# A change to a kernel

A Trainium2 kernel in raw Bass. Each change is traced through the code before it is run; then its result is given, and at the end why.

## The inputs

From the reference program:

~~~python
D_MODEL = 1024
BATCH = 1
SEQ = 128
DEPTH = 2
DEC_BATCH = 1
DEC_SEQ = 128
PAST_LEN = 128
GRID_W = 64
D_CONV = 512
N_HEADS = 8
HEAD_DIM = 64
V_DIM = 2 * HEAD_DIM
ATTN_W = N_HEADS * V_DIM
AXIS_DIM = HEAD_DIM // 2
ROPE_BASE = 10000.0
Q_BLOCK = 128
D_FF = 2816
N_EXPERTS = 8
TOP_K = 2
D_FF_EXPERT = 1408
N_DENSE = (DEPTH + 1) // 2
N_MOE = DEPTH // 2
ALPHA = (2 * DEPTH) ** 0.25
BETA = (8 * DEPTH) ** -0.25
LN_EPS = 1e-5
D_IN = 3 * D_CONV + 3 * ATTN_W + 2 * D_MODEL
IN_SPLITS = [D_CONV, 2 * D_CONV, 3 * D_CONV, 3 * D_CONV + ATTN_W, 3 * D_CONV + 2 * ATTN_W,
             3 * D_CONV + 3 * ATTN_W, 3 * D_CONV + 3 * ATTN_W + D_MODEL]
kernel_name = 'hybrid_diffusion_conv_diffattn_step'
_drawn_inputs = setup_inputs
def setup_inputs(seed: int = 0) -> dict:
    key = jax.random.key(seed)
    ks = iter(jax.random.split(key, 40))
    def nrm(shape, scale):
        return jax.random.normal(next(ks), shape, jnp.float32) * scale
    d = D_MODEL
    return {
        'x_prompt': nrm((BATCH, SEQ, d), 1.0),
        'x_sample': nrm((DEC_BATCH, DEC_SEQ, d), 1.0),
        'cache_k': nrm((DEC_BATCH, DEPTH, N_HEADS, PAST_LEN, V_DIM), 1.0),
        'cache_v': nrm((DEC_BATCH, DEPTH, N_HEADS, PAST_LEN, V_DIM), 1.0),
        'c': nrm((DEC_BATCH, d), 1.0),
        'c_ctx': nrm((d,), 1.0),
        'ln_in_g': 1.0 + nrm((d,), 0.02),
        'ln_in_b': nrm((d,), 0.02),
        'ada_w': nrm((DEPTH, d, 6 * d), 0.5 * d ** -0.5),
        'ada_b': nrm((DEPTH, 6 * d), 0.02),
        'w_in': nrm((DEPTH, d, D_IN), d ** -0.5),
        'conv_w': nrm((DEPTH, 3, D_CONV), 0.5),
        'conv_b': nrm((DEPTH, D_CONV), 0.02),
        'w_conv_out': nrm((DEPTH, D_CONV, d), D_CONV ** -0.5),
        'lam_q1': nrm((DEPTH, HEAD_DIM), 0.1),
        'lam_k1': nrm((DEPTH, HEAD_DIM), 0.1),
        'lam_q2': nrm((DEPTH, HEAD_DIM), 0.1),
        'lam_k2': nrm((DEPTH, HEAD_DIM), 0.1),
        'subln_g': 1.0 + nrm((DEPTH, V_DIM), 0.02),
        'w_attn_out': nrm((DEPTH, ATTN_W, d), ATTN_W ** -0.5),
        'w_out': nrm((DEPTH, d, d), BETA * d ** -0.5),
        'ln1_g': 1.0 + nrm((DEPTH, d), 0.02),
        'ln1_b': nrm((DEPTH, d), 0.02),
        'ln2_g': 1.0 + nrm((DEPTH, d), 0.02),
        'ln2_b': nrm((DEPTH, d), 0.02),
        'ffn_w_gate': nrm((N_DENSE, d, D_FF), d ** -0.5),
        'ffn_w_up': nrm((N_DENSE, d, D_FF), d ** -0.5),
        'ffn_w_down': nrm((N_DENSE, D_FF, d), BETA * D_FF ** -0.5),
        'moe_router': nrm((N_MOE, d, N_EXPERTS), d ** -0.5),
        'moe_w_gate': nrm((N_MOE, N_EXPERTS, d, D_FF_EXPERT), d ** -0.5),
        'moe_w_up': nrm((N_MOE, N_EXPERTS, d, D_FF_EXPERT), d ** -0.5),
        'moe_w_down': nrm((N_MOE, N_EXPERTS, D_FF_EXPERT, d), BETA * D_FF_EXPERT ** -0.5),
    }
def setup_inputs(seed=0):
    import zlib
    import numpy as np
    out = dict(_drawn_inputs(seed))
    spreads = {}
    factors = {'ln_in_b': 2.677,
     'conv_b': 31.312,
     'lam_q1': 7.013,
     'lam_k1': 8.0,
     'lam_q2': 6.765,
     'lam_k2': 8.0,
     'subln_g': 39.687,
     'ln_in_g': 2.774}
    for name, (base, spread) in spreads.items():
        noise = np.random.default_rng([zlib.crc32(name.encode()), seed]).standard_normal(out[name].shape)
        drawn = base * np.exp(spread * noise) if base else spread * noise
        out[name] = __import__('jax').numpy.asarray(drawn.astype(out[name].dtype))
    for name, factor in factors.items():
        out[name] = (out[name] * factor).astype(out[name].dtype)
    return out
~~~

## The kernel

This version passes the check below. Parts that the changes do not touch are left out, as marked.

~~~python
import math
from contextlib import ExitStack
import concourse.bass as bass
from concourse import mybir
F32 = mybir.dt.float32
F32R = mybir.dt.float32r
ALU = mybir.AluOpType
ACT = mybir.ActivationFunctionType
AX_X = mybir.AxisListType.X
P = 128
D = 1024
KD = D // P
T = 128
G = 2
DEPTH = 2
# ... lines 16 to 23 left out
DENSE_PARTS = 2816 // FF
COL = 512
D_IN = 6656
IN_BLOCKS = D_IN // COL
ADA_BLOCKS = 6 * D // COL
QUAD = 4
QUADS = DEPTH * ADA_BLOCKS // QUAD
WIDE = (COL, COL, FF - 2 * COL)
ALPHA = (2 * DEPTH) ** 0.25
EPS = 1e-5
SCALE = HD ** -0.5
SLOTS = 3
PARTS = 4
UNIT = 1024
DOWN = [(0, 4), (4, 8), (8, 11)]
# ... lines 39 to 45 stand in the diff
V_LN = V_CW + V_LAYER * DEPTH
N_VEC = 5 * DEPTH + 8 + 1
def program(nc, a, out):
    with ExitStack() as ctx:
        def sb(name, shape, dt=F32):
# ... lines 51 to 53 left out
        raw = sb("raw", [P, SLOTS, PARTS * UNIT])
        w_hi = sb("w_hi", [P, PARTS, UNIT], F32R)
        w_lo = sb("w_lo", [P, PARTS, UNIT], F32R)
        xT_hi = sb("xT_hi", [P, KD, G, T], F32R)
        xT_lo = sb("xT_lo", [P, KD, G, T], F32R)
# ... lines 59 to 76 left out
        st = sb("st", [P, G, 2, 6])
        mv = sb("mv", [P, G, 2])
        sd = sb("sd", [P, G + 1])
        rstd = sb("rstd", [P, G])
        nmr = sb("nmr", [P, G])
# ... lines 82 to 89 left out
        eps_c = sb("eps_c", [P, 1])
        r_raw = sb("r_raw", [P, KD, NE])
        r_hi = sb("r_hi", [P, KD, 66], F32R)
        r_lo = sb("r_lo", [P, KD, 66], F32R)
# ... lines 94 to 97 left out
        before = sb("before", [P, P])
# ... lines 99 to 109 left out
        bank = [ctx.enter_context(nc.psum_tensor(f"bank{i}", [P, COL], F32)) for i in range(8)]
# ... lines 111 to 114 left out
        xhat = flat[:, B_V * 1024:(B_V + 2) * 1024].rearrange("p (g d) -> p g d", g=G)
        modulated = flat[:, B_Q * 1024:(B_Q + 2) * 1024].rearrange("p (g k t) -> p g k t", g=G, k=KD)
        gate_bc = [[flat[:, b * 1024:(b + 1) * 1024] for b in bs] for bs in ((B_K, B_K + 1), (B_U, B_GATTN + 1))]
# ... lines 118 to 131 left out
        ln_gb = [flat[:, b * 1024:(b + 2) * 1024].rearrange("p (w d) -> p w d", w=2) for b in (B_GCONV, 0, 0, 0, 0)]
# ... lines 133 to 154 left out
        raw_in = [[sem(f"raw_in{i}_{u}") for u in range(2)] for i in range(SLOTS)]
        hi_done = sem("hi_done")
        lo_done = sem("lo_done")
# ... lines 158 to 161 left out
        ld_c, ld_cache, ld_ln = sem("ld_c"), sem("ld_cache"), sem("ld_ln")
# ... lines 163 to 168 left out
        stats_ok, std_ok, nmr_ok, xhat_ok, x_ok = (sem(n) for n in ("stats_ok", "std_ok", "nmr_ok", "xhat_ok", "x_ok"))
        group_out = sem("group_out")
        ada_cols, ada_kept, coef_ok = sem("ada_cols"), sem("ada_kept"), sem("coef_ok")
        xhat_t, mod_act, mod_dve, mod_hi, mod_ok = (sem(n) for n in ("xhat_t", "mod_act", "mod_dve", "mod_hi", "mod_ok"))
# ... lines 173 to 175 left out
        idled = sem("idled")
# ... lines 177 to 190 left out
        rows_zero, x_sent, x_in, gx_t, gx_hi, gx_ok = (sem(n) for n in ("rows_zero", "x_sent", "x_in", "gx_t", "gx_hi", "gx_ok"))
        y_ok, y_sent, y_kept, y_gated = (sem(n) for n in ("y_ok", "y_sent", "y_kept", "y_gated"))
        y_in = [[sem(f"y_in{i}_{g}") for g in range(G)] for i in range(2)]
        r_zero, r_parts, r_mm, r_row, r_col, r_max, r_exp = (
            sem(n) for n in ("r_zero", "r_parts", "r_mm", "r_row", "r_col", "r_max", "r_exp"))
        Q_LAYER = (IN_BLOCKS + 5) // SLOTS
        Q_EXPERT = PER_EXPERT // SLOTS
        turn0 = [0, Q_LAYER + DENSE_PARTS * Q_EXPERT]
# ... lines 199 to 239 left out
        def ring(q, s, half):
            if isinstance(q, int) and q * SLOTS + s < N_FIXED:
                return seat(place["weights", q * SLOTS + s, half])
            return s, half, q + (RAW0 + 1)
        FULL = (COL, 4)
        KINDS = [(n, 4) for n in WIDE for _ in range(2)] + [(COL, k1 - k0) for k0, k1 in DOWN]
        def cut(kind, unit):
            n, chunks = kind
            first = 2 if chunks > 2 else 1
            return (0, first * n) if unit % 2 == 0 else (first * n, (chunks - first) * n)
# ... lines 250 to 253 left out
        def multiplied(eng, q, s, unit=PARTS - 1):
            eng.wait_ge(parts_free, q * (PARTS * SLOTS) + (PARTS * s + unit + 1 + PARTS))
        block = ctx.enter_context(nc.Block())
        @block.sync
        def _(sp):
            def free(i):
                if i >= 2 * SLOTS:
                    kind, n, half = stream[i - 2 * SLOTS]
                    if kind == "ada":
                        sp.wait_ge(ada_sum, 2 * n + half + 1)
                    else:
                        sp.wait_ge(lo_done, PARTS * n + 2 * half + 2)
# ... lines 266 to 289 left out
            def expert(q, w, others, others_at=SLOTS):
                for j in range(PER_EXPERT):
                    if j == others_at:
                        others()
                    for half in range(2):
                        s = j % SLOTS
                        sp.wait_ge(lo_done, (q + (j // SLOTS - 1)) * (PARTS * SLOTS) + (PARTS * s + 2 * half + 2))
# ... lines 297 to 302 left out
            for i, (kind, n, half) in enumerate(stream):
                free(i)
                r, part, _ = seat(i)
# ... lines 306 to 310 left out
            def first_rows():
                sp.wait_ge(x_sent, 16 * 2 * G)
                sp.wait_ge(gx_t, 1)
                x_load(1)
            def one(p, e):
                def between():
                    y_store(p - 1, y_sent)
                    sp.wait_ge(gx_t, p + 1)
# ... lines 319 to 327 left out
            for g in range(G):
                for half in range(2):
                    sp.wait_ge(x_ok, 2 * DEPTH + 2 * g + half + 1)
                    sp.dma_start(out[g][0][:, half * COL:(half + 1) * COL], x[:, g, half * COL:(half + 1) * COL]).then_inc(stored, 16)
            sp.wait_ge(kv_kept, 64 * DEPTH)
            sp.wait_ge(stored, 16 * 2 * G)
        @block.gpsimd
        def _(pool):
            n_self = [0]
            def then(ins):
                n_self[0] += 1
                ins.then_inc(pool_s, 1)
                pool.wait_ge(pool_s, n_self[0])
# ... lines 341 to 345 left out
            pool.sem_inc(ident_ok, 1)
# ... lines 347 to 351 left out
            pool.sem_inc(const_ok, 1)
# ... lines 353 to 356 left out
            pool.dma_start(bias_rows[0:DEPTH * 6 * KD, :], a["ada_b"].rearrange("l (n p) -> (l n) p", p=P)).then_inc(ld_vec, 16)
# ... lines 358 to 363 left out
            for n, (g, b) in enumerate(((a["ln_in_g"], a["ln_in_b"]), (a["ln1_g"][0], a["ln1_b"][0]),
                                        (a["ln2_g"][0], a["ln2_b"][0]), (a["ln1_g"][1], a["ln1_b"][1]))):
                vec(V_LN + n * 16, g, KD)
                vec(V_LN + n * 16 + KD, b, KD)
# ... lines 368 to 372 left out
            then(pool.affine_select(out=before[:, :], in_=all_ones[:, :], compare_op=ALU.is_gt, fill=0.0, base=0,
                                    pattern=[[1, P]], channel_multiplier=-1))
            then(pool.memset(pad[:, :, :], 0.0))
            pool.sem_inc(const_ok, 1)
# ... lines 377 to 392 stand in the diff
                pool.dma_start(ln_gb[n][:, 0, :], g.unsqueeze(0).to_broadcast([P, D])).then_inc(ld_ln, 16)
                pool.dma_start(ln_gb[n][:, 1, :], b.unsqueeze(0).to_broadcast([P, D])).then_inc(ld_ln, 16)
# ... lines 395 to 401 stand in the diff
            for l in range(DEPTH):
                if l:
                    pool.wait_ge(j_sq, JOBS * l)
                for i, name in enumerate(("lam_q1", "lam_k1", "lam_q2", "lam_k2")):
# ... lines 406 to 411 left out
                make_x(2 * l)
# ... lines 413 to 420 left out
                pool.dma_start(gate_rows[2 * l:2 * l + 2].rearrange("n g (k d) -> k n g d", d=P),
                               ada_rows[0:KD, 0, :].rearrange("k (n g d) -> k n g d", n=2, d=P)).then_inc(gate_kept, 16)
                pool.wait_ge(gate_kept, 16 * (l + 1))
                pool.wait_ge(kv_kept, 64 * (l + 1))
                for n in (2 * l, 2 * l + 1):
                    if n % 2:
                        pool.wait_ge(merged, 2 * l + 2)
# ... lines 428 to 435 stand in the diff
                    then(pool.memset(x_slot, 0.0))
                    for i in range(PASSES + 1):
                        pool.dma_start(x_rows[i * P:(i + 1) * P, :], x_slot).then_inc(rows_zero, 16)
# ... lines 439 to 453 stand in the diff
                for i in range(2):
                    pool.indirect_dma_start(best_y[i][:, g, :], None, y_rows,
                                            bass.IndirectOffsetOnAxis(ap=row_no[:, i, g:g + 1], axis=0)).then_inc(y_in[i][g], 16)
        @block.scalar
        def _(act):
            act_n = [0]
            def then(ins):
                act_n[0] += 1
                ins.then_inc(act_s, 1)
                act.wait_ge(act_s, act_n[0])
            def hi(q, s, units=range(PARTS), kind=FULL):
                for unit in units:
                    at, n = cut(kind, unit)
                    r, half, turn = ring(q, s, unit // 2)
                    if unit % 2 == 0:
                        act.wait_ge(raw_in[r][half], turn * 16)
                    act.wait_ge(parts_free, q * (PARTS * SLOTS) + (PARTS * s + unit + 1))
                    at += half * 2 * UNIT
                    nc.scalar.activation(w_hi[:, unit, 0:n], raw[:, r, at:at + n], ACT.Copy).then_inc(hi_done, 1)
            def ln_std(n, g):
                act.wait_ge(stats_ok, G * n + g + 1)
                nc.scalar.activation(sd[:, g:g + 1], mv[:, g, 1:2], ACT.Sqrt, bias=eps_c[:, 0:1]).then_inc(std_ok, 1)
            def ln_scale(n, g):
# ... lines 477 to 513 stand in the diff
                    act.wait_ge(ada_kept, i - 1)
                nc.scalar.activation(ada_rows[:, i % 2, :], bank[ADA][:, :], ACT.Copy).then_inc(ada_out, 1)
            def gates_in_rows(l):
                act.wait_ge(gate_t, l + 1)
                nc.scalar.activation(ada_rows[0:KD, 0, :], bank[0][0:KD, :], ACT.Copy).then_inc(gate_row, 1)
            def expert(q, ec, last):
                for j in range(PER_EXPERT):
                    nq, ns, n = q + (j + 1) // SLOTS, (j + 1) % SLOTS, (KINDS + [FULL])[j + 1]
                    ahead = j < PER_EXPERT - 1 or not last
                    if ahead:
                        hi(nq, ns, (0, 1), n)
# ... lines 525 to 541 left out
            def gathered(p):
                for i in range(2):
                    act.wait_ge(gx_t, p + 1)
                    nc.scalar.activation(xT_hi[:, 4 * i:4 * i + 4, 0, :], four(bank[i]), ACT.Copy).then_inc(gx_hi, 1)
            def one_pass(q, p, last):
                for j in range(PER_EXPERT):
                    nq, ns, n = q + (j + 1) // SLOTS, (j + 1) % SLOTS, (KINDS + [FULL])[j + 1]
                    ahead = j < PER_EXPERT - 1 or not last
                    if j in (3, 5, 7):
# ... lines 551 to 553 left out
                        nc.scalar.activation(hT_hi[:, k0:k1, 0, :], bank[4 + c % 2][:, 0:(k1 - k0) * T].rearrange("p (k t) -> p k t", t=T),
                                             ACT.Copy).then_inc(hT_hi_ok, 1)
# ... lines 556 to 563 left out
                    if j == 8:
# ... lines 565 to 569 left out
                        nc.scalar.activation(y_slot[:, 0:COL], bank[6][:, :], ACT.Copy).then_inc(y_ok, 1)
# ... lines 571 to 577 left out
                    if j == 8:
                        multiplied(act, q + j // SLOTS, j % SLOTS)
                        nc.scalar.activation(y_slot[:, COL:2 * COL], bank[7][:, :], ACT.Copy).then_inc(y_ok, 1)
                    if j in (0, 2, 4):
                        c, n = j // 2, WIDE[j // 2]
                        multiplied(act, q + j // SLOTS, j % SLOTS)
                        nc.scalar.activation(h[:, 0, c * COL:c * COL + n], bank[c % 2][:, 0:n], ACT.Silu).then_inc(g_silu, 1)
            act.wait_ge(c_zero, 1)
            act.dma_start(c_rows[0:KD, :], a["c_ctx"].rearrange("(n p) -> n p", p=P)).then_inc(ld_c, 16)
            act.dma_start(c_rows[KD:2 * KD, :], a["c"][0].rearrange("(n p) -> n p", p=P)).then_inc(ld_c, 16)
            act.wait_ge(c_t, 1)
            nc.scalar.activation(cond[:, :, :], bank[7][:, 0:2 * KD].rearrange("p (g k) -> p g k", g=G), ACT.Silu).then_inc(silu_ok, 1)
            act.wait_ge(silu_ok, 1)
            act.wait_ge(cond_zero, 1)
            at = G * (QUAD - 1)
            nc.scalar.activation(cond_st[:, :, at:at + G], cond[:, :, :].rearrange("p g k -> p k g"), ACT.Copy).then_inc(silu_ok, 1)
# ... lines 594 to 598 left out
            ada_copy(0)
            for l in range(DEPTH):
                q0 = turn0[l]
                if l == 0:
# ... lines 603 to 613 stand in the diff
                    if b < B_GCONV:
                        if b == B_V:
                            act.wait_ge(x_ok, 2 * l + 1)
                        nc.scalar.activation(blk(b, 0), banks[0][:, :], ACT.Copy).then_inc(in_out0, 1)
# ... lines 618 to 620 left out
                def conv_part(c):
                    act.wait_ge(conv_f, KC * l + c + 1)
                    nc.scalar.activation(hT_hi[:, c, :, :], conv_res(c), ACT.Copy).then_inc(conv_hi, 1)
                def qk_kept(j):
# ... lines 625 to 628 left out
                    nc.scalar.activation(qkT[:, j % 2, 0:n], bank[QK][:, 0:n], ACT.Copy).then_inc(j_qkT, 1)
                def exponentials(j):
# ... lines 631 to 634 left out
                    for i in range(2):
                        ins = nc.scalar.activation(e_buf[:, j % 2, i, 0:n], scores(i)[:, 0:n], ACT.Exp,
                                                   bias=nmx[:, j % 2, i:i + 1], scale=SCALE,
# ... lines 638 to 644 left out
                def heads_std(half):
                    act.wait_ge(j_sq, JOBS * l + JOBS // 2 * (half + 1))
                    at = slice(JOBS // 2 * half, JOBS // 2 * (half + 1))
                    nc.scalar.activation(osd[:, at], osq[:, at], ACT.Sqrt, bias=eps_c[:, 0:1], scale=1.0 / VD).then_inc(osd_ok, 1)
                def heads_turned(some):
                    for i in some:
                        act.wait_ge(oT_t, 4 * l + i + 1)
                        k0 = 4 - 4 * (i // 2)
                        nc.scalar.activation(hT_hi[:, k0:k0 + 4, i % 2, :], four(bank[i]), ACT.Copy,
                                             scale=sublng[:, l:l + 1]).then_inc(oT_hi, 1)
# ... lines 655 to 659 left out
                for tick in range(1, TICKS + 1):
                    pos, unit = divmod(tick - 1, PARTS)
                    if l == 0 and tick == 2:
                        act.wait_ge(ld_small, 32)
                        act.wait_ge(r_zero, 1)
                        act.wait_ge(idled, 1)
                        nc.scalar.activation(r_hi[:, :, 0:NE], r_raw[:, :, :], ACT.Copy).then_inc(r_parts, 1)
# ... lines 667 to 707 left out
                else:
                    act.wait_ge(slot_mm, 1)
                    nc.scalar.activation(slot_no, bank[3][:, P:2 * P], ACT.Copy).then_inc(slot_ok, 1)
# ... lines 711 to 716 left out
                    act.sem_inc(y_sent, 16)
                    for i, picked in enumerate((sel_half, gx_t)):
                        act.wait_ge(picked, 1)
                        nc.scalar.activation(xT_hi[:, 4 * i:4 * i + 4, 0, :], four(bank[i]), ACT.Copy).then_inc(gx_hi, 1)
# ... lines 721 to 730 left out
        def _(dve):
            dve_n = [0]
            V = nc.vector
            def then(ins):
                dve_n[0] += 1
                ins.then_inc(dve_s, 1)
                dve.wait_ge(dve_s, dve_n[0])
            def lo(q, s, units=range(PARTS), kind=FULL):
                for unit in units:
                    at, n = cut(kind, unit)
                    r, half, _ = ring(q, s, unit // 2)
                    dve.wait_ge(hi_done, q * (PARTS * SLOTS) + (PARTS * s + unit + 1))
                    at += half * 2 * UNIT
                    V.tensor_tensor(w_lo[:, unit, 0:n], raw[:, r, at:at + n], w_hi[:, unit, 0:n].bitcast(F32),
                                    ALU.subtract).then_inc(lo_done, 1)
            def statistics(g):
                for half in range(2):
                    ins = V.bn_stats(st[:, g, half, :], x[:, g, half * COL:(half + 1) * COL])
                then(ins)
                V.bn_aggr(mv[:, g, :], st[:, g, :, :].rearrange("p a b -> p (a b)")).then_inc(stats_ok, 1)
            def scales(n, g):
                dve.wait_ge(std_ok, G * n + g + 1)
# ... lines 753 to 810 stand in the diff
                    ahead = j < PER_EXPERT - 1 or not last
                    if ahead:
                        lo(nq, ns, (0, 1), n)
                    if j in (2, 4, 6):
# ... lines 815 to 817 left out
                        for g in range(G):
                            ins = V.tensor_tensor(hT_lo[:, k0:k1, g, :],
                                                  bank[2 + g][:, 0:(k1 - k0) * T].rearrange("p (k t) -> p k t", t=T),
                                                  hT_hi[:, k0:k1, g, :].bitcast(F32), ALU.subtract)
# ... lines 822 to 832 left out
            def route():
# ... lines 834 to 851 left out
                dve.sem_inc(mask_ok, 1)
                then(V.tensor_tensor(rs[:, 2, :], rs[:, 1, :], rs[:, 0, :], ALU.subtract))
                dve.sem_inc(r_max, 1)
# ... lines 855 to 867 left out
            def places():
# ... lines 869 to 888 left out
                V.tensor_scalar(row_no[:, :, :], row_f[:, :, :], float(NE * P), None, ALU.add).then_inc(rows_ok, 1)
# ... lines 890 to 897 left out
                dve.sem_inc(plan_ok, 1)
                then(V.tensor_scalar(off[:, 0:1], plan_f[:, 0:1], -float(P), float(NE * P + 1), ALU.mult, ALU.add))
                then(V.tensor_scalar(last_rel[:, :, :], row_f[:, :, :], off[:, 0:1], None, ALU.add))
            def gathered(p):
                for i in range(2):
                    dve.wait_ge(gx_hi, p * 2 + (i + 1))
                    V.tensor_tensor(xT_lo[:, 4 * i:4 * i + 4, 0, :], four(bank[i]),
                                    xT_hi[:, 4 * i:4 * i + 4, 0, :].bitcast(F32), ALU.subtract).then_inc(gx_ok, 1)
            def back_selected():
# ... lines 907 to 912 left out
                V.tensor_tensor(last_sel, last_terms[:, 0], last_terms[:, 1], ALU.add).then_inc(back_sel, 1)
            def one_pass(q, p, last):
                for j in range(PER_EXPERT):
                    nq, ns, n = q + (j + 1) // SLOTS, (j + 1) % SLOTS, (KINDS + [FULL])[j + 1]
                    ahead = j < PER_EXPERT - 1 or not last
                    if j in (3, 5, 7):
# ... lines 919 to 921 left out
                        V.tensor_tensor(hT_lo[:, k0:k1, 0, :], bank[4 + c % 2][:, 0:(k1 - k0) * T].rearrange("p (k t) -> p k t", t=T),
                                        hT_hi[:, k0:k1, 0, :].bitcast(F32), ALU.subtract).then_inc(hT_ok, 1)
# ... lines 924 to 937 left out
            def expert_residual_norm(n):
                dve.wait_ge(gate_in[n % 2], 16 * G * (n // 2 + 1))
                dve.wait_ge(x_ok, n + 1)
                for g in range(G):
                    dve.wait_ge(y_in[1][g], 16)
                    dve.wait_ge(y_gated, g + 1)
                    V.scalar_tensor_tensor(out=best_y[0][:, g, :], in0=best_y[1][:, g, :], scalar=rs[:, 4, g:g + 1],
                                           in1=best_y[0][:, g, :], op0=ALU.mult, op1=ALU.add).then_inc(rows_summed, 1)
                for g in range(G):
                    for half in range(2):
                        dve.wait_ge(back_mm, 2 * g + half + 1)
                        at = slice(half * COL, (half + 1) * COL)
# ... lines 950 to 954 left out
                dve.wait_ge(ld_ln, 32 * (2 * DEPTH + 1))
                for g in range(G):
# ... lines 957 to 960 left out
                    for half in range(2):
                        at = slice(half * COL, (half + 1) * COL)
                        V.scalar_tensor_tensor(out=x[:, g, at], in0=x[:, g, at], scalar=rstd[:, g:g + 1], in1=ln_gb[2 * DEPTH][:, 1, at],
                                               op0=ALU.mult, op1=ALU.add).then_inc(x_ok, 1)
# ... lines 965 to 977 left out
            def rotate_sums(b):
                x1, x2, t4, _, _ = rotated(b)
# ... lines 980 to 984 left out
            V.memset(r_lo[:, :, :].bitcast(F32), 0.0).then_inc(r_zero, 1)
            def ada_keep(i, cols):
                v = 2 * (i % 3)
                bias = biasT[:, 16 * i:16 * (i + 1)].rearrange("p (b c) -> p b c", b=QUAD).unsqueeze(3).to_broadcast([P, QUAD, 4, G])
                then(V.tensor_tensor(adaT[:, i // 3, v:v + 2, :, :].rearrange("p v (h c) g -> p (v h) c g", h=2),
                                     cols.rearrange("p (c b g) -> p b c g", b=QUAD, g=G), bias, ALU.add))
                dve.sem_inc(ada_kept, 1)
# ... lines 992 to 998 left out
            def coefficients(n):
                l, i, ln = n // 2, n % 2, V_LN + n * 2 * KD
                ln_g = vecT[:, ln:ln + KD].unsqueeze(2).to_broadcast([P, KD, G])
                ln_b = vecT[:, ln + KD:ln + 2 * KD].unsqueeze(2).to_broadcast([P, KD, G])
                V.scalar_tensor_tensor(out=modA[:, n], in0=adaT[:, l, 3 * i + 1], scalar=1.0, in1=ln_g, op0=ALU.add, op1=ALU.mult)
                then(V.scalar_tensor_tensor(out=modB[:, n], in0=adaT[:, l, 3 * i + 1], scalar=1.0, in1=ln_b, op0=ALU.add,
                                            op1=ALU.mult))
                then(V.tensor_tensor(modB[:, n], modB[:, n], adaT[:, l, 3 * i], ALU.add))
                dve.sem_inc(coef_ok, 1)
            coefficients(0)
            for l in range(DEPTH):
                q0 = turn0[l]
# ... lines 1011 to 1026 stand in the diff
                    if b == B_V:
                        dve.wait_ge(x_ok, 2 * l + 1)
                    V.tensor_copy(blk(b, 1), in_banks(pos)[1][:, :]).then_inc(in_out1, 1)
                def conv(c):
                    dve.wait_ge(conv_t, KC * l + c + 1)
                    w = [vecT[:, V_CW + V_LAYER * l + 4 * i + c:V_CW + V_LAYER * l + 4 * i + c + 1] for i in range(3)]
                    bias = vecT[:, V_CB + V_LAYER * l + c:V_CB + V_LAYER * l + c + 1]
                    t = bank[ADA][:, :].rearrange("p (w g t) -> p w g t", w=2, g=G)
                    then(V.tensor_copy(pad[:, :, 1:T + 1], t[:, 1]))
                    then(V.tensor_scalar(cv[:, :, :], pad[:, :, 0:T], w[0], bias, ALU.mult, ALU.add))
# ... lines 1037 to 1050 left out
                def heads_scaled(half):
                    at = slice(JOBS // 2 * half, JOBS // 2 * (half + 1))
# ... lines 1053 to 1055 left out
                    V.tensor_tensor(o, o, ors[:, at].unsqueeze(2).to_broadcast([P, 8, VD]), ALU.mult).then_inc(on_ok, 1)
                def heads_rests(some):
                    for i in some:
                        dve.wait_ge(oT_hi, 4 * l + i + 1)
                        k0 = 4 - 4 * (i // 2)
                        at = (slice(None), slice(k0, k0 + 4), i % 2, slice(None))
                        V.scalar_tensor_tensor(out=hT_lo[at], in0=four(bank[i]), scalar=sublng[:, l:l + 1],
                                               in1=hT_hi[at].bitcast(F32), op0=ALU.mult, op1=ALU.subtract).then_inc(oT_ok, 1)
# ... lines 1064 to 1070 left out
                def difference(j):
# ... lines 1072 to 1076 left out
                    V.scalar_tensor_tensor(out=p_buf[:, y, 0:n], in0=e_buf[:, y, 1, 0:n], scalar=rsum[:, r, 1:2],
                                           in1=e_buf[:, y, 0, 0:n], op0=ALU.mult, op1=ALU.add).then_inc(j_p, 1)
# ... lines 1079 to 1084 left out
                for tick in range(1, TICKS + 1):
                    pos, unit = divmod(tick - 1, PARTS)
                    if tick == 3:
# ... lines 1088 to 1093 left out
                        for i in range(2):
                            ins = V.tensor_tensor_reduce(out=lamv[:, 2 * i, :], in0=lamv[:, 2 * i, :], in1=lamv[:, 2 * i + 1, :],
                                                         scale=1.0, scalar=0.0, op0=ALU.mult, op1=ALU.add,
# ... lines 1097 to 1120 left out
                    if unit == 3 and pos - 1 in ROTATED:
                        rotate_sums(ORDER_IN[pos - 1])
                        dve.sem_inc(roped, 1)
                    if tick == GCU_AT:
# ... lines 1125 to 1127 left out
                        dve.sem_inc(gcu_ok, 1)
# ... lines 1129 to 1154 left out
                def merged_rests(some):
                    for i in some:
                        dve.wait_ge(m_hi, 4 * l + i + 1)
                        at = (slice(None), slice(4 * (i // 2), 4 * (i // 2) + 4), i % 2, slice(None))
                        V.tensor_tensor(xT_lo[at], four(bank[i]), xT_hi[at].bitcast(F32), ALU.subtract).then_inc(m_ok, 1)
                lo(q0 + 1, 1, (0,))
                merge(0)
                lo(q0 + 1, 1, (1,))
                merged_rests((0, 1))
                lo(q0 + 1, 1, (2,))
                merge(1)
                lo(q0 + 1, 1, (3,))
                lo(q0 + 1, 2, (0, 1))
                merged_rests((2, 3))
                lo(q0 + 1, 2, (2, 3))
                q0 += 2
# ... lines 1171 to 1182 stand in the diff
                    gathered(0)
                    lo(q0, 0, (2, 3))
                    gates()
                    one_pass(q0, 0, False)
# ... lines 1187 to 1192 left out
        def _(pe):
            def mm3(o, hi, lo, wh, wl, start, stop):
                pe.matmul(o, hi, wh, start=start, stop=False)
                pe.matmul(o, lo, wh, start=False, stop=False)
                return pe.matmul(o, hi, wl, start=False, stop=stop)
            def unit_ready(q, s, unit):
# ... lines 1199 to 1208 stand in the diff
                            unit_ready(q, 0, unit)
                        for k in range(2):
                            kk = 2 * unit + k
                            ins = mm3(o, xT_hi[:, kk, g, :], xT_lo[:, kk, g, :], part(w_hi, unit, k, n),
                                      part(w_lo, unit, k, n), kk == 0, kk == KD - 1)
# ... lines 1214 to 1239 left out
            def rows_by_group(q, s, lhs_hi, lhs_lo, k0, k1):
                first = cut((1, k1 - k0), 0)[1]
                for g in range(G):
                    for unit in range(PARTS):
# ... lines 1244 to 1246 left out
                        for k in range(c0, c1):
                            ins = mm3(ACC[g][unit // 2][:, :], lhs_hi[:, k, g, :], lhs_lo[:, k, g, :],
                                      part(w_hi, unit, k - c0, COL), part(w_lo, unit, k - c0, COL), False, k == k1 - 1)
                        if g == G - 1:
                            ins.then_inc(parts_free, 1)
# ... lines 1252 to 1267 stand in the diff
                    for g in range(G):
                        ins = pe.matmul(bank[0][0:KD, (G * i + g) * P:(G * i + g + 1) * P], adaT[:, l, 2 + 3 * i, :, g], ident[:, :],
                                        start=True, stop=True)
                ins.then_inc(gate_t, 1)
            def expert(q, ec, start, last, norm):
# ... lines 1273 to 1309 left out
            def gather(p):
# ... lines 1311 to 1313 left out
                ins.then_inc(gx_t, 1)
# ... lines 1315 to 1355 left out
            pe.sem_inc(parts_free, PARTS)
# ... lines 1357 to 1360 left out
            def ada_half(h):
# ... lines 1362 to 1366 left out
                at = G * (QUAD - 1 - v)
# ... lines 1368 to 1383 left out
            for g in range(G):
                transpose_xhat(0, g)
            for n in range(6, 8):
                ada_half(n)
# ... lines 1388 to 1400 stand in the diff
                        pe.wait_ge(ada_out, quads(l)[-1] + 1)
                    else:
                        pe.wait_ge(conv_f, KC * l + c)
                    for i, b in enumerate((B_GB, B_GC)):
                        for g in range(G):
                            ins = pe.transpose(bank[ADA][:, (2 * i + g) * T:(2 * i + g + 1) * T],
                                               work[:, b, g * COL + c * P:g * COL + (c + 1) * P], ident[:, :])
# ... lines 1408 to 1514 left out
                for unit in rows(q0 + 1, 1, ACC, xT_hi, xT_lo, 0, 4, True, False):
                    if unit == 1:
                        turn_merged((2, 3))
                pe.wait_ge(m_ok, 4 * l + 4)
# ... lines 1519 to 1530 stand in the diff
                    for e in range(DENSE_PARTS):
# ... lines 1532 to 1545 stand in the diff
                        pe.matmul(bank[2][0:66, 0:G * T], r_lo[:, k, :], x_hi, start=False, stop=False)
                        ins = pe.matmul(bank[2][0:66, 0:G * T], r_hi[:, k, :], x_lo, start=False, stop=k == KD - 1)
                    ins.then_inc(r_mm, 1)
                    pe.wait_ge(r_row, 1)
# ... lines 1550 to 1571 left out
                    ins.then_inc(gx_t, 1)
# ... lines 1573 to 1614 left out
~~~

## The check

Each version is built for the chip and then run in the instruction-level simulator with its race detector on. The run must end, and the outputs must be finite and agree with the reference within bounds. A version can fail by a data race, a semaphore race, a deadlock, NaN or inf, wrong values, a read of memory that it has not written, or a refusal by the build. The simulator fills memory that was never written with NaN and refuses most reads of bytes that still belong to an earlier tile.

## Change 1, to the kernel above

~~~diff
--- before.py
+++ after.py
@@ -39,7 +39,7 @@
 CHUNKS = len(DOWN)
 PER_EXPERT = 2 * CHUNKS + len(DOWN)
 JOBS = HEADS * G
-IDLE_BEFORE, IDLE_BEHIND = 8, 16
+IDLE = 8
 PASSES = NE + 3
 B_GB, B_GC, B_U, B_Q, B_K, B_V, B_GCONV, B_GATTN = 0, 1, 2, 3, 5, 7, 9, 11
 V_CW, V_CB, V_SG, V_LAYER = 0, 12, 16, 17
@@ -377,16 +377,6 @@
             pool.wait_ge(ada_sum, 2 * QUAD)
             pool.dma_start(rope[:, :, :], a["rope"]).then_inc(ld_small, 16)
             pool.dma_start(r_raw[:, :, :], a["moe_router"][0].rearrange("(k p) e -> p k e", p=P)).then_inc(ld_small, 16)
-            def rests(q, s, kind=FULL):
-                pool.wait_ge(lo_done, q * (PARTS * SLOTS) + PARTS * s)
-                for unit in range(PARTS):
-                    at, n = cut(kind, unit)
-                    r, half, _ = ring(q, s, unit // 2)
-                    pool.wait_ge(hi_done, q * (PARTS * SLOTS) + (PARTS * s + unit + 1))
-                    at += half * 2 * UNIT
-                    pool.tensor_tensor(w_lo[:, unit, 0:n], raw[:, r, at:at + n], w_hi[:, unit, 0:n].bitcast(F32),
-                                       ALU.subtract)\
-                        .then_inc(lo_done, 1)
             def load_ln(n):
                 g, b = [(a["ln_in_g"], a["ln_in_b"]), (a["ln1_g"][0], a["ln1_b"][0]), (a["ln2_g"][0], a["ln2_b"][0]),
                         (a["ln1_g"][1], a["ln1_b"][1]), (a["ln2_g"][1], a["ln2_b"][1])][n]
@@ -395,7 +385,7 @@
             def make_x(n):
                 pool.wait_ge(ld_ln, 32 * (n + 1))
                 for g in range(G):
-                    pool.wait_ge(xhat_ok, G * n + g + 1)
+                    pool.wait_ge(xhat_ok, 2 * (G * n + g + 1))
                     then(pool.tensor_tensor(x[:, g, :], xhat[:, g, :], ln_gb[n][:, 0, :], ALU.mult))
                     then(pool.tensor_tensor(x[:, g, :], x[:, g, :], ln_gb[n][:, 1, :], ALU.add))
                 pool.sem_inc(x_ok, 1)
@@ -428,8 +418,6 @@
                     for g in range(G):
                         pool.dma_start(gate_bc[n % 2][g], gate_rows[n, g:g + 1, :].to_broadcast([P, D])).then_inc(gate_in[n % 2], 16)
                 if l == 0:
-                    pool.wait_ge(nmr_ok, G + 1)
-                    rests(turn0[l] + Q_LAYER, 0)
                     pool.wait_ge(h_ok, 1)
                     make_x(1)
                     load_ln(2)
@@ -439,15 +427,19 @@
                     for p in range(NE - 1, PASSES):
                         pool.dma_start(y_rows[p * P:(p + 1) * P, :], x_slot).then_inc(rows_zero, 16)
                     pool.wait_ge(rows_zero, 16 * (PASSES + 1 + PASSES - (NE - 1)))
-                    pool.wait_ge(nmr_ok, G * 2 + 1)
-                    rests(turn0[1], 0)
             pool.wait_ge(rows_ok, 1)
             for g in range(G):
                 pool.wait_ge(xt_ok, 2 * g + 2)
                 for i in range(2):
                     pool.indirect_dma_start(x_rows, bass.IndirectOffsetOnAxis(ap=row_no[:, i, g:g + 1], axis=0),
                                             tokens[:, g, :], None).then_inc(x_sent, 16)
-            make_x(3)
+            pool.wait_ge(ld_ln, 32 * 2 * DEPTH)
+            for i in range(2 * G):
+                pool.wait_ge(gx_t, i + 2)
+                g = i // 2
+                then(pool.tensor_tensor(x[:, g, :], x[:, g, :] if i % 2 else xhat[:, g, :], ln_gb[3][:, i % 2, :],
+                                        ALU.add if i % 2 else ALU.mult))
+            pool.sem_inc(x_ok, 1)
             load_ln(4)
             pool.wait_ge(y_kept, 16)
             for g in range(G):
@@ -477,37 +469,44 @@
                 act.wait_ge(nmr_ok, G * n + g + 1)
                 if n % 2 == 1:
                     act.wait_ge(kv_kept, 64 * (n // 2 + 1))
-                nc.scalar.activation(xhat[:, g, :], x[:, g, :], ACT.Identity, bias=nmr[:, g:g + 1], scale=rstd[:, g:g + 1])\
-                    .then_inc(xhat_ok, 1)
+                for half in range(2):
+                    at = slice(half * COL, (half + 1) * COL)
+                    nc.scalar.activation(xhat[:, g, at], x[:, g, at], ACT.Identity, bias=nmr[:, g:g + 1], scale=rstd[:, g:g + 1])\
+                        .then_inc(xhat_ok, 1)
             def modulate(n, g):
-                act.wait_ge(xhat_t, G * n + g + 1)
+                act.wait_ge(xhat_t, 2 * (G * n + g) + 1)
                 for k in range(4):
                     ins = nc.scalar.activation(modulated[:, g, k, :], bank[4 * g][:, k * T:(k + 1) * T], ACT.Identity,
                                                bias=modB[:, n, k, g:g + 1], scale=modA[:, n, k, g:g + 1])
                 ins.then_inc(mod_act, 1)
-            def modulated_hi(n, g):
+            def modulated_hi(n, g, half):
                 act.wait_ge(mod_act, G * n + g + 1)
-                act.wait_ge(mod_dve, G * n + g + 1)
-                nc.scalar.activation(xT_hi[:, :, g, :], modulated[:, g, :, :], ACT.Copy).then_inc(mod_hi, 1)
+                if half:
+                    act.wait_ge(mod_dve, G * n + g + 1)
+                at = slice(4 * half, 4 * half + 4)
+                nc.scalar.activation(xT_hi[:, at, g, :], modulated[:, g, at, :], ACT.Copy).then_inc(mod_hi, 1)
             def to_next(n, q):
-                hi(q, 0, (0, 1))
+                if n % 2:
+                    nc.scalar.activation(sd[:, G:G + 1], eps_c[:, 0:1], ACT.Sqrt)
+                hi(q, 0, (0,))
                 ln_std(n, 0)
                 ln_scale(n, 0)
-                if n < 2 * DEPTH - 1:
-                    hi(q, 0, (2,))
                 act.wait_ge(coef_ok, n + 1)
                 modulate(n, 0)
                 if n < 2 * DEPTH - 1:
-                    modulated_hi(n, 0)
-                    hi(q, 0, (3,))
+                    for half in range(2):
+                        modulated_hi(n, 0, half)
+                    hi(q, 0, (1, 2, 3))
                 ln_std(n, 1)
                 ln_scale(n, 1)
                 if n == 2 * DEPTH - 1:
-                    modulated_hi(n, 0)
+                    for half in range(2):
+                        modulated_hi(n, 0, half)
                 modulate(n, 1)
-                modulated_hi(n, 1)
+                for half in range(2):
+                    modulated_hi(n, 1, half)
                 if n == 2 * DEPTH - 1:
-                    hi(q, 0, (2, 3))
+                    hi(q, 0, (1, 2, 3))
             def ada_copy(i):
                 act.wait_ge(ada_sum, 2 * QUAD * (i + 1))
                 if i >= 2:
@@ -603,11 +602,13 @@
                     hi(0, 0, (0,))
                     act.wait_ge(coef_ok, 1)
                     modulate(0, 0)
-                    modulated_hi(0, 0)
+                    for half in range(2):
+                        modulated_hi(0, 0, half)
                     hi(0, 0, (1, 2))
                     modulate(0, 1)
                     hi(0, 0, (3,))
-                    modulated_hi(0, 1)
+                    for half in range(2):
+                        modulated_hi(0, 1, half)
                 def evacuated(pos):
                     b, banks = ORDER_IN[pos], in_banks(pos)
                     multiplied(act, *slot(l, pos))
@@ -753,58 +754,73 @@
                 then(V.reciprocal(rstd[:, g:g + 1], sd[:, g:g + 1]))
                 V.scalar_tensor_tensor(out=nmr[:, g:g + 1], in0=mv[:, g, 0:1], scalar=-1.0, in1=rstd[:, g:g + 1],
                                        op0=ALU.mult, op1=ALU.mult).then_inc(nmr_ok, 1)
-            def rests_by_pool(q, s):
-                dve.wait_ge(lo_done, q * (PARTS * SLOTS) + (PARTS * s + PARTS))
             def layer_norm(n):
                 for g in range(G):
                     statistics(g)
                 for g in range(G):
                     scales(n, g)
             def modulate(n, g):
-                dve.wait_ge(xhat_t, G * n + g + 1)
+                dve.wait_ge(xhat_t, 2 * (G * n + g + 1))
                 for k in range(4, KD):
                     ins = V.tensor_scalar(modulated[:, g, k, :], bank[4 * g + 1][:, (k - 4) * T:(k - 3) * T],
                                           modA[:, n, k, g:g + 1], modB[:, n, k, g:g + 1], ALU.mult, ALU.add)
                 ins.then_inc(mod_dve, 1)
-            def modulated_rests(n, g):
-                dve.wait_ge(mod_hi, G * n + g + 1)
-                V.tensor_tensor(xT_lo[:, :, g, :], modulated[:, g, :, :], xT_hi[:, :, g, :].bitcast(F32), ALU.subtract)\
+            def modulated_rests(n, g, half):
+                dve.wait_ge(mod_hi, 2 * (G * n + g) + half + 1)
+                at = slice(4 * half, 4 * half + 4)
+                V.tensor_tensor(xT_lo[:, at, g, :], modulated[:, g, at, :], xT_hi[:, at, g, :].bitcast(F32), ALU.subtract)\
                     .then_inc(mod_ok, 1)
             def residual_norm(n, q):
                 dve.wait_ge(gate_in[n % 2], 16 * G * (n // 2 + 1))
+                dve.wait_ge(x_ok, n + 1)
                 def gated(g, half):
                     bc = gate_bc[n % 2][g][:, half * COL:(half + 1) * COL]
-                    return V.tensor_tensor(bc, bank[4 + 2 * g + half][:, :], bc, ALU.mult)
-                def add(g):
-                    then(V.scalar_tensor_tensor(out=x[:, g, :], in0=x[:, g, :], scalar=ALPHA, in1=gate_bc[n % 2][g],
+                    then(V.tensor_tensor(bc, bank[4 + 2 * g + half][:, :], bc, ALU.mult))
+                def added(g, half):
+                    at = slice(half * COL, (half + 1) * COL)
+                    then(V.scalar_tensor_tensor(out=x[:, g, at], in0=x[:, g, at], scalar=ALPHA, in1=gate_bc[n % 2][g][:, at],
                                                 op0=ALU.mult, op1=ALU.add))
-                dve.wait_ge(group_out, 2 * n + 1)
-                gated(0, 0)
-                dve.wait_ge(group_out, 2 * n + 2)
-                then(gated(0, 1))
-                dve.wait_ge(x_ok, n + 1)
-                add(0)
-                statistics(0)
+                def half_statistics(g, half):
+                    then(V.bn_stats(st[:, g, half, :], x[:, g, half * COL:(half + 1) * COL]))
+                    if half:
+                        V.bn_aggr(mv[:, g, :], st[:, g, :, :].rearrange("p a b -> p (a b)")).then_inc(stats_ok, 1)
+                for half in range(2):
+                    dve.wait_ge(group_out, 2 * n + half + 1)
+                    gated(0, half)
+                    added(0, half)
+                    half_statistics(0, half)
+                scales(n + 1, 0)
+                if n < 2 * DEPTH - 2:
+                    lo(q + 1, 0, (0,))
                 multiplied(dve, q, 2, 1)
                 gated(1, 0)
-                scales(n + 1, 0)
-                multiplied(dve, q, 2)
-                then(gated(1, 1))
-                add(1)
+                added(1, 0)
+                half_statistics(1, 0)
                 if n < 2 * DEPTH - 2:
                     modulate(n + 1, 0)
-                    modulated_rests(n + 1, 0)
-                    statistics(1)
+                    multiplied(dve, q, 2)
+                    gated(1, 1)
+                    modulated_rests(n + 1, 0, 0)
+                    added(1, 1)
+                    modulated_rests(n + 1, 0, 1)
+                    half_statistics(1, 1)
+                    lo(q + 1, 0, (1,))
                     scales(n + 1, 1)
+                    lo(q + 1, 0, (2,))
                     modulate(n + 1, 1)
+                    lo(q + 1, 0, (3,))
                 else:
-                    statistics(1)
+                    multiplied(dve, q, 2)
+                    gated(1, 1)
+                    added(1, 1)
+                    half_statistics(1, 1)
+                    scales(n + 1, 1)
                     modulate(n + 1, 0)
-                    scales(n + 1, 1)
-                    lo(q + 1, 0, (0, 1))
+                    for half in range(2):
+                        modulated_rests(n + 1, 0, half)
                     modulate(n + 1, 1)
-                    modulated_rests(n + 1, 0)
-                modulated_rests(n + 1, 1)
+                for half in range(2):
+                    modulated_rests(n + 1, 1, half)
             def expert(q, ec, last):
                 for j in range(PER_EXPERT):
                     nq, ns, n = q + (j + 1) // SLOTS, (j + 1) % SLOTS, (KINDS + [FULL])[j + 1]
@@ -1011,16 +1027,16 @@
                 if l == 0:
                     modulate(0, 0)
                     lo(0, 0, (0,))
-                    modulated_rests(0, 0)
+                    for half in range(2):
+                        modulated_rests(0, 0, half)
                     lo(0, 0, (1, 2))
                     modulate(0, 1)
                     lo(0, 0, (3,))
-                    modulated_rests(0, 1)
+                    for half in range(2):
+                        modulated_rests(0, 1, half)
                     for i in range(DEPTH):
                         then(V.tensor_scalar(sublng[:, i:i + 1], vecT[:, V_SG + V_LAYER * i:V_SG + V_LAYER * i + 1],
                                              1.0 - lam_init(i), None, ALU.mult))
-                if l:
-                    rests_by_pool(q0, 0)
                 def evacuated(pos):
                     b = ORDER_IN[pos]
                     multiplied(dve, *slot(l, pos))
@@ -1171,12 +1187,11 @@
                 residual_norm(2 * l, q0 - 1)
                 if l == 0:
                     for e in range(DENSE_PARTS):
-                        if e == 0:
-                            rests_by_pool(q0, 0)
                         expert(q0 + e * Q_EXPERT, e, e + 1 == DENSE_PARTS)
                     residual_norm(1, q0 + DENSE_PARTS * Q_EXPERT - 1)
                 else:
                     V.memset(wide[:, :, :], 0.0)
+                    lo(q0, 0, (0, 1))
                     route()
                     first_tokens()
                     places()
@@ -1199,10 +1214,18 @@
                 pe.wait_ge(lo_done, q * (PARTS * SLOTS) + (PARTS * s + unit + 1))
             def part(w, unit, k, n):
                 return w[:, unit, k * n:(k + 1) * n]
+            idle_hi, idle_lo = (w[:, :, :].rearrange("p k e -> p (k e)") for w in (r_hi, r_lo))
+            def idle_products(n, b=2):
+                for i in range(n):
+                    ins = pe.matmul(bank[b][:, :], idle_lo[:, 0:P], idle_hi[:, 0:COL], start=i == 0, stop=i == n - 1)
+                return ins
             def first_block(q, outs, n, norm):
                 for g, o in enumerate(outs):
-                    pe.wait_ge(mod_ok, G * norm + g + 1)
                     for unit in range(PARTS):
+                        if unit % 2 == 0:
+                            pe.wait_ge(mod_ok, 2 * (G * norm + g) + unit // 2 + 1)
+                        if norm and g == 0 and unit == 1:
+                            idle_products(IDLE)
                         if norm and g == 0 and unit == 2:
                             transpose_xhat(norm, 1)
                         if g == 0:
@@ -1252,16 +1275,13 @@
                         elif unit % 2 == 1:
                             ins.then_inc(group_out, 1)
             def transpose_xhat(n, g):
-                pe.wait_ge(xhat_ok, G * n + g + 1)
                 for k in range(KD):
+                    if k % 4 == 0:
+                        pe.wait_ge(xhat_ok, 2 * (G * n + g) + k // 4 + 1)
                     ins = pe.transpose(bank[4 * g + k // 4][:, (k % 4) * T:(k % 4 + 1) * T],
                                        xhat[:, g, k * P:(k + 1) * P], ident[:, :])
-                ins.then_inc(xhat_t, 1)
-            idle_hi, idle_lo = (w[:, :, :].rearrange("p k e -> p (k e)") for w in (r_hi, r_lo))
-            def idle_products(n, b=2):
-                for i in range(n):
-                    ins = pe.matmul(bank[b][:, :], idle_lo[:, 0:P], idle_hi[:, 0:COL], start=i == 0, stop=i == n - 1)
-                return ins
+                    if k % 4 == 3:
+                        ins.then_inc(xhat_t, 1)
             def gates_turned(l):
                 pe.wait_ge(ada_kept, (4, 6)[l])
                 for i in range(2):
@@ -1388,13 +1408,12 @@
             pe.wait_ge(r_zero, 1)
             idle_products(3, 7)
             ada_turn(0, bank[2][:, 0:4 * G * QUAD])
-            idle_products(IDLE_BEHIND, 7).then_inc(idled, 1)
+            idle_products(16, 7).then_inc(idled, 1)
             for l in range(DEPTH):
                 q0 = turn0[l]
                 if l:
-                    idle_products(IDLE_BEFORE)
                     transpose_xhat(2 * l, 0)
-                    idle_products(IDLE_BEHIND)
+                    idle_products(IDLE)
                 def conv_transposes(c):
                     if c == 0:
                         pe.wait_ge(gcu_ok, l + 1)
@@ -1519,12 +1538,11 @@
                 rows_by_group(q0 + 1, 2, xT_hi, xT_lo, 4, 8)
                 q0 += 2
                 pe.wait_ge(r_parts, 2)
-                idle_products(IDLE_BEFORE)
                 transpose_xhat(2 * l + 1, 0)
                 if l:
                     pe.matmul(bank[3][:, P:2 * P], all_ones[:, :], before[:, :], start=True, stop=False)
                     pe.matmul(bank[3][:, P:2 * P], all_ones[:, :], ident[:, :], start=False, stop=True).then_inc(slot_mm, 1)
-                idle_products(IDLE_BEHIND)
+                idle_products(IDLE)
                 if l:
                     transpose_xhat(2 * l + 1, 1)
                 if l == 0:
@@ -1532,14 +1550,14 @@
                         expert(q0 + e * Q_EXPERT, e, e == 0, e == DENSE_PARTS - 1, None if e else 1)
                 else:
                     def tokens_turned(g, banks):
-                        pe.wait_ge(mod_hi, G * 3 + g + 1)
+                        pe.wait_ge(mod_hi, 2 * (G * 3 + g + 1))
                         for k in range(KD):
                             ins = pe.transpose(banks[k // 4][:, (k % 4) * T:(k % 4 + 1) * T], modulated[:, g, k, :], ident[:, :])
                             if k % 4 == 3:
                                 ins.then_inc(xt_t, 1)
                     tokens_turned(0, bank[6:8])
-                    idle_products(IDLE_BEFORE)
-                    pe.wait_ge(mod_ok, G * 4)
+                    idle_products(IDLE)
+                    pe.wait_ge(mod_ok, 2 * G * 4)
                     for k in range(KD):
                         x_hi, x_lo = (w[:, k, :, :].rearrange("p g t -> p (g t)") for w in (xT_hi, xT_lo))
                         pe.matmul(bank[2][0:66, 0:G * T], r_hi[:, k, :], x_hi, start=k == 0, stop=False)
~~~

### Trace

1. Hunks in order.
- Constants: `IDLE = 8` replaces `IDLE_BEFORE, IDLE_BEHIND`.
- Pool: `rests` and its two calls go, with waits on `nmr_ok`. `make_x` counts `xhat_ok` doubly. `make_x(3)` becomes four steps paced by `gx_t`.
- ACT: `ln_scale` and `modulated_hi` work by halves. `to_next` reorders `hi` and adds a Sqrt into `sd[:, G:G+1]`.
- DVE: `residual_norm` works by halves and takes over `lo(q + 1, 0, …)`. `rests_by_pool` goes, and `lo(q0, 0, (0, 1))` moves in front of `route()`.
- PE: `first_block` waits by halves and runs `idle_products(IDLE)` into bank 2. `transpose_xhat` signals by halves. The idle counts change, and the `mod_hi` and `mod_ok` thresholds double.

2. `xhat_ok` now rises 4 per norm. For n=1, g=0, PE waits `2*(G*n+g)+k//4+1`, which is 5 then 6. Pool waits `2*(2+0+1)`=6 before it overwrites x. That covers both ACT halves, so x is not rewritten under a reader.

3. `xhat_t` rises after k=3 (bank `4*g`) and k=7 (bank `4*g+1`). For n=2, g=1, ACT waits 11 and reads bank 4; DVE waits 12 and reads bank 5. PE may be filling bank 5 while ACT reads bank 4. The Trainium skill's PSUM page makes collisions a matter of bank and quadrant, and these are different banks.

4. `mod_hi`: can ACT half 0 run before DVE's columns exist? It reads k 0..3, which ACT wrote, after `mod_act`. Half 1 adds `mod_dve`. `modulated_rests` waits `2*(G*n+g)+half+1`; for n=0 these are 1, 2, 3, 4, two increments per group. `tokens_turned` waits 14 and 16, both halves each time. `mod_ok` reaches 16 after n=3, matching `2 * G * 4`.

5. Can `xT` or PSUM be overwritten too early now that half a group suffices? ACT writes `xT_hi` only after `xhat_t`, and PE issues those transposes behind the old matmuls; the TensorE page states that matmuls complete in order. In the first branch `gated(1, 1)`, with its `then` wait, precedes `modulated_rests(n + 1, 0, 0)`. Banks 6 and 7 are therefore read out before `first_block` receives its first `mod_ok`.

6. `residual_norm`, n=0. `gated(0, 0)` waits `group_out` 1 and reads bank 4; half 1 waits 2 and reads bank 5. `added` and `bn_stats` carry `then`, and `bn_aggr` follows both statistics, so each same-engine read-after-write has a semaphore wait. `multiplied(dve, q, 2, 1)` covers bank 6 and `multiplied(dve, q, 2)` bank 7. Transposes of g=1 into banks 4 and 5 require `xhat_ok` of g=1, which follows every `gated`.

7. Is there a cycle at the weight handoff? ACT's `hi(q, 0, (0,))` needs `parts_free` 12q+1. The initial 4 plus the previous turn's last slot gives exactly that after group 1's unit 0. PE needs nothing from DVE's residual for it, since slot 2's `lo` was issued earlier. DVE `lo` unit 0 follows `scales(n + 1, 0)`, which needs `std_ok`, issued behind that `hi`.

8. ACT then waits `mod_dve` for half 1; DVE `modulate(n + 1, 0)` precedes. From PE, `hi(q, 0, (1, 2, 3))` needs only old units, which PE finishes before the transposes. DVE `lo` unit 1 follows, then `scales(n + 1, 1)`, then units 2 and 3. PE at unit 2 transposes g=1, needing the scale but not unit 2's weights. DVE's `modulate(n + 1, 1)` needs that transpose, for which units 0 and 1 are ready. The chain runs forward only.

9. n=2 takes the `else`. ACT's `modulated_hi(3, 0, …)` stands after `ln_scale(3, 1)`; DVE issues `scales(3, 1)` before waiting for `mod_hi` 13. `lo(q0, 0, (0, 1))` needs `hi` unit 1, which ends `to_next(3)` and asks only for PE's completed slots. DVE's `modulate(3, 1)` and both rests of group 1 precede it, so ACT reaches that `hi` and PE's router can start.

10. Removed `rests`: units 0..3 of both turns must still come once. n=0 and n=1 issue lo(0), (1), (2), (3) at `q + 1`, namely `q0` for the expert and `turn0[1]`. DVE is now the writer at both turns. Pool keeps `h_ok` before `make_x(1)`, and `make_x` itself waits for the norm it needs. The kind at slot 0 is (512, 4), equal to `FULL`.

11. Pool's late steps: `ld_ln` 128 is the old `32*(3+1)`. The `gx_t` waits are 2, 3, 4, 5, while `gathered(p)` waits `p+1` through later passes, so 5 is reached. Is `xhat` finished without its own wait? `gx_t` follows PE's `mod_ok` 16 wait, which follows `mod_hi`, `xhat_t` and `xhat_ok`. `expert_residual_norm` still waits `x_ok` 4. No printed pass line waits for that `x_ok`, and printed users of x come after it. Other tenants of xhat's blocks during the passes are unprinted, though the old addition was not held in front of the passes either.

12. The early `x_ok` wait in `residual_norm` asks for `make_x(n)`, which depends on xhat of norm n and on `h_ok`, both earlier than the residual. It closes no loop.

13. Would the idle products in `first_block` destroy a sum? They start a group in bank 2 between units 0 and 2 of g=0. If `outs[0]` were bank 2, the products of k 0 and 1 would vanish. The deciding `in_banks` and the expert's outs are not printed. The printed `one_pass` gate uses `bank[c % 2]`, and transposed h uses `bank[2 + g]`, which suggests gate blocks in 0 and 1; for the in-projection nothing decides. The operands are initialised: PE waited `r_parts` 2 before norm 1, and 8*66=528 covers 512 columns.

14. The added Sqrt reads `eps_c` and writes `sd` column 2 of 3, apart from the statistics columns. The operands are legal for ACT. `idle_products` is defined before use, and `transpose_xhat` is bound before any call. Unprinted waits on the doubled semaphores cannot be checked.

15. Forecast: the printed counts agree and every chain runs forward, so a pass is expected. The riskiest new access is the bank 2 write inside `first_block`, if the outs share it; its destination is unprinted. The riskiest access that does close is the half-ready `first_block`, closed by `gated(1, 1)` standing before `modulated_rests(n + 1, 0, 0)`.

Verdict before the run: it passes the check (chance of passing: 77 in 100).

### Result

The version passed the check. It also gave the right result on a Trainium2 chip.

## Why change 1 passed

A near version failed with a data race:

~~~text
PsumBankConflict: PSUM bank conflict (core 0): DVE READ(bank1) and the earlier Activation READ(bank1) both use PSUM bank 1, partitions 0-31, and nothing orders them: the earlier instruction is Activation instruction #206 and engine DVE is only synchronized with Activation instructions through #201.
Prior Instruction I-1459 : ACT Activation wait:S[xhat_t]>=6 out=[dt.float32@work_set+3584:[[13312, 128], [1, 128]]] in=[dt.float32@bank1_set:[[512, 128], [1, 128]], dt.float32@modB_set+24:[[64, 128], [1, 1]], dt.float32@modA_set+24:[[64, 128], [1, 1]], 0] func=ActivationFunctionType.Identity  update:S[mod_act]++1
[cut]
~~~

From that version to this one:

~~~diff
--- before.py
+++ after.py
@@ -41,5 +41,4 @@
 JOBS = HEADS * G
 IDLE = 8
-BY_ACT = (4, 5, 5, 4)
 PASSES = NE + 3
 B_GB, B_GC, B_U, B_Q, B_K, B_V, B_GCONV, B_GATTN = 0, 1, 2, 3, 5, 7, 9, 11
@@ -476,14 +475,11 @@
                         .then_inc(xhat_ok, 1)
             def modulate(n, g):
-                for k in range(BY_ACT[n]):
-                    if k % 4 == 0:
-                        act.wait_ge(xhat_t, 2 * (G * n + g) + k // 4 + 1)
-                    ins = nc.scalar.activation(modulated[:, g, k, :], bank[4 * g + k // 4][:, k % 4 * T:(k % 4 + 1) * T], ACT.Identity,
+                act.wait_ge(xhat_t, 2 * (G * n + g) + 1)
+                for k in range(4):
+                    ins = nc.scalar.activation(modulated[:, g, k, :], bank[4 * g][:, k * T:(k + 1) * T], ACT.Identity,
                                                bias=modB[:, n, k, g:g + 1], scale=modA[:, n, k, g:g + 1])
-                    if k >= 3:
-                        ins.then_inc(mod_act, 1)
+                ins.then_inc(mod_act, 1)
             def modulated_hi(n, g, half):
-                begun = sum(BY_ACT[i // G] - 3 for i in range(G * n + g))
-                act.wait_ge(mod_act, begun + (BY_ACT[n] - 3 if half else 1))
+                act.wait_ge(mod_act, G * n + g + 1)
                 if half:
                     act.wait_ge(mod_dve, G * n + g + 1)
@@ -766,5 +762,5 @@
             def modulate(n, g):
                 dve.wait_ge(xhat_t, 2 * (G * n + g + 1))
-                for k in range(BY_ACT[n], KD):
+                for k in range(4, KD):
                     ins = V.tensor_scalar(modulated[:, g, k, :], bank[4 * g + 1][:, (k - 4) * T:(k - 3) * T],
                                           modA[:, n, k, g:g + 1], modB[:, n, k, g:g + 1], ALU.mult, ALU.add)
~~~

The near version broke at the split of `modulate` between ACT and DVE. Each group's transposes fill two banks, `4 * g` and `4 * g + 1`, and both engines evacuate them; for n=1, g=0, the case in the message, nothing orders one against the other. The passing lines part the work at the bank border: ACT runs `for k in range(4)` on `bank[4 * g]`, DVE runs `for k in range(4, KD)` on `bank[4 * g + 1]`. So the two never read one bank there.

The near version used `BY_ACT = (4, 5, 5, 4)`. For n=1 and n=2 ACT also took k=4, which is the first column block of `bank[4 * g + k // 4]`, bank 1 for g=0, while DVE began at k=5 in the same bank. The message names the pair: an ACT Identity activation reading bank 1 after `xhat_t`>=6 (n=1, g=0, second half: 2*2+1+1) and a DVE read of bank 1. DVE waited for the same `xhat_t` 6, so PE ordered both but neither ordered the other.

The rule is on the PSUM page and in the message: two engines in one bank and quadrant collide, reads against reads included. Disjoint columns do not help.

The trace in hindsight. Step 3 decided it: ACT reads bank `4*g`, DVE bank `4*g+1`. It tested PE against ACT only and did not name the ACT and DVE pair, though its banks close that too. Not shown by the printed lines, though not false: step 11's "while `gathered(p)` waits `p+1` through later passes, so 5 is reached" infers increments from waits, which holds only if those later passes run; the increments are PE's, two of them printed (one in `gather(p)`), and the calls of `gather(p)` and of `gathered(p)` beyond `gathered(0)` are left out. Steps 11 and 13 rest on left-out lines: other tenants of xhat's blocks, and whether `first_block`'s outs include bank 2. The pass settles both doubts for this run, and that `gx_t` reaches 5. Step 15 ranked the bank 2 write as riskiest; the near version's fault lay at the `modulate` split instead.

To carry over. When a change moves PSUM evacuation between ACT and DVE, list the bank each engine reads at each loop index, and require different banks (or quadrants) or a semaphore between them, even for two reads of disjoint columns.
